# A change to a kernel

A Trainium2 kernel in raw Bass. Each change is traced through the code before it is run; then its result is given, and at the end why.

## The inputs

From the reference program:

~~~python
D_MODEL = 1024
BATCH = 1
SEQ = 512
DEPTH = 2
GRID_W = 64
CTX_LEN = 256
NA_HEADS = 6
NA_DIM = 64
NA_WIN_ROWS = 8
NA_WIN_COLS = 16
MLA_HEADS = 4
MLA_Q_RANK = 256
MLA_KV_RANK = 128
MLA_NOPE = 128
MLA_ROPE = 64
MLA_V = 128
MLA_BLOCK = 128
SWA_HEADS = 6
SWA_KV_HEADS = 2
SWA_DIM = 64
SWA_WINDOW = 128
SWA_BLOCK = 128
N_EXPERTS = 16
EXPERT_FF = 1024
CAPACITY_FACTOR = 2
N_BRANCH = 3
ROPE_BASE = 10000.0
EPS = 1e-6
NA_W = NA_HEADS * NA_DIM
MLA_QK = MLA_NOPE + MLA_ROPE
MLA_W = MLA_HEADS * MLA_V
SWA_W = SWA_HEADS * SWA_DIM
SWA_KV_W = SWA_KV_HEADS * SWA_DIM
IN_SPLITS = (NA_W, NA_W, NA_W, MLA_Q_RANK, MLA_KV_RANK, MLA_ROPE, SWA_W, SWA_KV_W, SWA_KV_W, N_BRANCH * D_MODEL)
D_IN = sum(IN_SPLITS)
kernel_name = 'hybrid_na_mla_swa_ecmoe_dit'
_drawn_inputs = setup_inputs
def setup_inputs(seed: int = 0) -> dict:
    key = jax.random.key(seed)
    ks = jax.random.split(key, 32)
    L, D = DEPTH, D_MODEL
    def nrm(k, shape, scale):
        return jax.random.normal(k, shape, jnp.float32) * scale
    def gain(k, shape):
        return 1.0 + 0.1 * jax.random.normal(k, shape, jnp.float32)
    return {
        'x': nrm(ks[0], (BATCH, SEQ, D), 1.0),
        'c': nrm(ks[1], (BATCH, D), 1.0),
        'ctx': nrm(ks[2], (BATCH, CTX_LEN, D), 1.0),
        'c_ctx': nrm(ks[3], (D,), 1.0),
        'norm1_g': gain(ks[4], (L, D)),
        'norm2_g': gain(ks[5], (L, D)),
        'w_ada': nrm(ks[6], (L, D, 6 * D), 0.5 * D ** -0.5),
        'b_ada': nrm(ks[7], (L, 6 * D), 0.01),
        'w_in': nrm(ks[8], (L, D, D_IN), D ** -0.5),
        'na_q_g': gain(ks[9], (L, NA_DIM)),
        'na_k_g': gain(ks[10], (L, NA_DIM)),
        'na_rpb': nrm(ks[11], (L, NA_HEADS, 2 * NA_WIN_ROWS - 1, 2 * NA_WIN_COLS - 1), 0.5),
        'mla_q_norm': gain(ks[12], (L, MLA_Q_RANK)),
        'mla_w_uq': nrm(ks[13], (L, MLA_Q_RANK, MLA_HEADS * MLA_QK), MLA_Q_RANK ** -0.5),
        'mla_kv_norm': gain(ks[14], (L, MLA_KV_RANK)),
        'mla_w_ukv': nrm(ks[15], (L, MLA_KV_RANK, MLA_HEADS * (MLA_NOPE + MLA_V)), MLA_KV_RANK ** -0.5),
        'mla_q_g': gain(ks[16], (L, MLA_QK)),
        'mla_k_g': gain(ks[17], (L, MLA_QK)),
        'swa_q_g': gain(ks[18], (L, SWA_DIM)),
        'swa_k_g': gain(ks[19], (L, SWA_DIM)),
        'swa_sink': nrm(ks[20], (L, SWA_HEADS), 0.5),
        'w_na_o': nrm(ks[21], (L, NA_W, D), NA_W ** -0.5),
        'w_mla_o': nrm(ks[22], (L, MLA_W, D), MLA_W ** -0.5),
        'w_swa_o': nrm(ks[23], (L, SWA_W, D), SWA_W ** -0.5),
        'w_o': nrm(ks[24], (L, D, D), D ** -0.5),
        'router': nrm(ks[25], (L, D, N_EXPERTS), D ** -0.5),
        'w_gate': nrm(ks[26], (L, N_EXPERTS, D, EXPERT_FF), D ** -0.5),
        'w_up': nrm(ks[27], (L, N_EXPERTS, D, EXPERT_FF), D ** -0.5),
        'w_down': nrm(ks[28], (L, N_EXPERTS, EXPERT_FF, D), EXPERT_FF ** -0.5),
    }
def setup_inputs(seed=0):
    import zlib
    import numpy as np
    out = dict(_drawn_inputs(seed))
    spreads = {}
    factors = {'norm1_g': 6.546,
     'b_ada': 6.248,
     'na_q_g': 8.0,
     'na_k_g': 8.0,
     'na_rpb': 6.832,
     'mla_q_norm': 8.0,
     'mla_kv_norm': 8.0,
     'mla_q_g': 8.0,
     'mla_k_g': 8.0,
     'swa_q_g': 8.0,
     'swa_k_g': 8.0,
     'swa_sink': 8.0}
    for name, (base, spread) in spreads.items():
        noise = np.random.default_rng([zlib.crc32(name.encode()), seed]).standard_normal(out[name].shape)
        drawn = base * np.exp(spread * noise) if base else spread * noise
        out[name] = __import__('jax').numpy.asarray(drawn.astype(out[name].dtype))
    for name, factor in factors.items():
        out[name] = (out[name] * factor).astype(out[name].dtype)
    return out
~~~

## The kernel

This version passes the check below. Parts that the changes do not touch are left out, as marked.

~~~python
from contextlib import ExitStack
import numpy as np
import concourse.bass as bass
from concourse import mybir
F32, F32R = mybir.dt.float32, mybir.dt.float32r
ALU = mybir.AluOpType
ACT = mybir.ActivationFunctionType
AX = mybir.AxisListType
ds = bass.ds
P = 128
GRID_W = 64
NA_HEADS, NA_DIM, NA_WIN_COLS = 6, 64, 16
MLA_HEADS, MLA_Q_RANK, MLA_KV_RANK, MLA_NOPE, MLA_ROPE, MLA_V = 4, 256, 128, 128, 64, 128
MLA_QK = MLA_NOPE + MLA_ROPE
SWA_HEADS, SWA_KV_HEADS, SWA_DIM, SWA_WINDOW = 6, 2, 64, 128
# ... lines 16 to 26 left out
C_SV = C_SK + SWA_KV_HEADS * SWA_DIM
C_GL = C_SV + SWA_KV_HEADS * SWA_DIM
GROUPS = [(C_NAQ, NA_W, False), (C_NAK, NA_W, True), (C_NAV, NA_W, True),
# ... lines 30 to 32 left out
    def __init__(self, eng, sem, base=0):
        self.eng, self.sem, self.base, self.n = eng, sem, base, 0
# ... lines 35 to 38 left out
def constants(S, L):
# ... lines 40 to 52 left out
    c0 = np.clip(col - NA_WIN_COLS // 2, 0, GRID_W - NA_WIN_COLS)
# ... lines 54 to 62 left out
def build(nc, x, c, ctx, c_ctx, norm1_g, norm2_g, w_ada, b_ada, w_in, na_q_g, na_k_g, na_rpb,
          mla_q_norm, mla_w_uq, mla_kv_norm, mla_w_ukv, mla_q_g, mla_k_g, swa_q_g, swa_k_g, swa_sink,
          w_na_o, w_mla_o, w_swa_o, w_o, router, w_gate, w_up, w_down, out, dbg=None, stop=None):
    _, S, D = x.shape
    L = ctx.shape[1]
    DEPTH = w_in.shape[0]
    T = S + L
    NT, NL = T // P, S // P
    KD = D // P
    NM = 6 * KD
    KL, KC = CAPACITY_FACTOR * S // N_EXPERTS, CAPACITY_FACTOR * L // N_EXPERTS
# ... lines 74 to 85 left out
    def sem(stack, name):
        nsem[0] += 1
        stack.sems.append(nc.alloc_semaphore(f"{name}_{nsem[0]}"))
        return stack.sems[-1]
    def sb(stack, name, shape, dtype=F32):
        nsem[0] += 1
        return stack.enter_context(nc.sbuf_tensor(f"{name}_{nsem[0]}", shape, dtype))
# ... lines 93 to 95 left out
    RPBW = 2 * GRID_W - 1
    rpb_pad = nc.dram_tensor("rpb_padded", [DEPTH, GRID_W, NA_HEADS * 15, RPBW], F32, kind="Internal").ap()
    with top:
# ... lines 99 to 107 left out
        ps = top.enter_context(nc.psum_tensor("ps", [P, 8, 512], F32))
        def streams(ctx_too):
            return [(0, 0, S), (1, S, L)][:1 + ctx_too]
        def finish(name):
            return stop == name
        def setup():
            with Scope() as st:
                rows = sb(st, "rows", [P, NT, D])
# ... lines 116 to 120 left out
                def _(sp):
                    sp.dma_start(ident[:], const["ident"]).then_inc(cl, 16)
                    sp.dma_start(crow[0:KD, :], c.rearrange("b (k p) -> (b k) p", p=P)).then_inc(cl, 16)
                    sp.dma_start(crow[KD:2 * KD, :], c_ctx.rearrange("(k p) -> k p", p=P)).then_inc(cl, 16)
                    sp.dma_start(rows[:, 0:NL, :], x[0].rearrange("(t p) d -> p t d", p=P)).then_inc(loaded, 16)
                    sp.dma_start(rows[:, NL:NT, :], ctx[0].rearrange("(t p) d -> p t d", p=P)).then_inc(loaded, 16)
                    sp.dma_start(cos[:].rearrange("p a b -> p (a b)"), const["cos"]).then_inc(cl, 16)
                    sp.dma_start(sin[:].rearrange("p a b -> p (a b)"), const["sin"]).then_inc(cl, 16)
                    sp.wait_ge(cl, 80)
                @block.gpsimd
                def _(pool):
                    nc.gpsimd.memset(ones[:], 1.0).then_inc(ready, 1)
# ... lines 133 to 147 left out
                def _(dve):
                    for k in range(KD):
                        dve.wait_ge(turned, 2 * k + 2)
                        nc.vector.tensor_copy(xT[:, k, 0:S], ps[:, 2 * (k % 2), 0:S]).then_inc(kept_v, 1)
                @block.scalar
                def _(act):
                    act.wait_ge(turned, 1)
                    nc.scalar.activation(cT[:].rearrange("p s k -> p (s k)"), ps[:, 7, 0:2 * KD], ACT.Silu)
                    for k in range(KD):
                        act.wait_ge(turned, 2 * k + 3)
                        nc.scalar.copy(xT[:, k, S:T], ps[:, 2 * (k % 2) + 1, 0:L]).then_inc(kept_a, 1)
        def modulation(l):
            NB = 6 * D // 512
            with Scope() as st:
# ... lines 162 to 164 left out
                wl = [sem(st, f"w_ada_loaded{s}") for s in range(2)]
                vl, mm_done, row_done = sem(st, "vec_loaded"), sem(st, "mod_mm"), sem(st, "mod_row")
# ... lines 167 to 170 left out
                def _(sp):
                    sp.dma_start(vrow[0:NM, :], b_ada[l].rearrange("(k p) -> k p", p=P)).then_inc(vl, 16)
                    sp.dma_start(vrow[NM:NM + KD, :], norm1_g[l].rearrange("(k p) -> k p", p=P)).then_inc(vl, 16)
                    sp.dma_start(vrow[NM + KD:, :], norm2_g[l].rearrange("(k p) -> k p", p=P)).then_inc(vl, 16)
                    for s in range(2):
                        sp.dma_start(wbuf[s][:], wv[:, :, s * 512:(s + 1) * 512]).then_inc(wl[s], 16)
                    with sp.Fori(0, NB // 2 - 1) as i:
                        for s in range(2):
                            sp.wait_ge(mm_done, 2 * i + s + 1)
                            sp.dma_start(wbuf[s][:], wv[:, :, ds((2 * i + s + 2) * 512, 512)]).then_inc(wl[s], 16)
                @block.tensor
                def _(pe):
                    pe.wait_ge(vl, 48)
                    nc.tensor.transpose(ps[:, 4, 0:NM + 2 * KD], vrow[:], ident[0:NM + 2 * KD, 0:NM + 2 * KD]).then_inc(vt, 1)
                    with pe.Fori(0, NB // 2) as i:
                        for s in range(2):
                            pe.wait_ge(wl[s], 16 * i + 16)
# ... lines 188 to 191 left out
                            mm.then_inc(mm_done, 1)
# ... lines 193 to 199 left out
                def _(dve):
# ... lines 201 to 205 left out
                    with dve.Fori(0, NB // 2) as i:
                        for s in range(2):
                            dve.wait_ge(mm_done, 2 * i + s + 1)
# ... lines 209 to 225 left out
        def norm(n, hT, ctx_too, ahead=None):
            W = T if ctx_too else S
            with Scope() as st:
# ... lines 229 to 235 left out
                def _(sp):
                    if ahead:
                        ahead(sp)
                @block.scalar
                def _(act):
                    for k in range(KD):
                        if k >= 2:
                            act.wait_ge(summed, k - 1)
                        nc.scalar.activation(sq[k % 2][:], xT[:, k, 0:W], ACT.Square).then_inc(squared, 1)
# ... lines 245 to 253 left out
                def _(pe):
                    for k in range(KD):
                        pe.wait_ge(squared, k + 1)
                        for s, t0, m in streams(ctx_too):
                            mm = nc.tensor.matmul(ps[:, s, 0:m], ones[:], sq[k % 2][:, t0:t0 + m],
                                                  start=(k == 0), stop=(k == KD - 1))
                        mm.then_inc(summed, 1)
                @block.vector
                def _(dve):
                    dve.wait_ge(summed, KD)
                    for s, t0, m in streams(ctx_too):
                        last = nc.vector.tensor_scalar(rs[:, t0:t0 + m], ps[:, s, 0:m], 1.0 / D, EPS, ALU.mult, ALU.add)
# ... lines 266 to 269 left out
                    for k in range(KD):
                        if k >= 2:
                            dve.wait_ge(done, k - 1)
                        nc.vector.tensor_tensor(tmp[k % 2][:], xT[:, k, 0:W], rs[:], ALU.mult).then_inc(scaled, 1)
        def projection(l, hT, proj, last_layer):
            NK, SLOTS = 2, 2
            with Scope() as st:
                h_hi, h_lo = (sb(st, f"h_{q}", [P, KD, T], F32R) for q in ("hi", "lo"))
                wbuf = [sb(st, f"w_in{s}", [P, NK, 448]) for s in range(SLOTS)]
                w_hi, w_lo = ([sb(st, f"w_in_{q}{s}", [P, NK, 448], F32R) for s in range(SLOTS)] for q in ("hi", "lo"))
                zrow = sb(st, "rpb_rows", [NA_HEADS * 15, DEPTH, RPBW]) if l == 0 else None
                zeroed, padded = sem(st, "rpb_zeroed"), sem(st, "rpb_padded")
                wl = [sem(st, f"w_in_loaded{s}") for s in range(SLOTS)]
                h_hi_made, h_lo_made, w_hi_made, w_lo_made = (sem(st, q) for q in ("h_hi", "h_lo", "w_in_hi", "w_in_lo"))
                multiplied, finished = sem(st, "proj_multiplied"), sem(st, "proj_finished")
                kept = [sem(st, "proj_kept_dve"), sem(st, "proj_kept_act")]
                block = st.enter_context(nc.Block())
                wv = w_in[l].rearrange("(k p) n -> p k n", p=P)
                work = [(g, t) for g in range(len(GROUPS)) for t in range(NT if not last_layer or GROUPS[g][2] else NL)]
                done_by = [sum(w[0] < g for w in work) for g in range(len(GROUPS) + 1)]
                UG = KD // NK
                N = UG * len(GROUPS)
                def unit_done(eng, n):
                    g, u = n // UG, n % UG
                    if u == UG - 1:
                        eng.wait_ge(finished, done_by[g + 1])
                    else:
                        eng.wait_ge(multiplied, g * (UG - 1) + u + 1)
# ... lines 298 to 315 stand in the diff
                    if l == 0:
                        nc.gpsimd.memset(zrow[:], 0.0).then_inc(zeroed, 1)
                @block.tensor
                def _(pe):
                    for n in range(N):
                        g, u = n // UG, n % UG
                        w = GROUPS[g][1]
                        if g == 0:
                            pe.wait_ge(h_hi_made, NK * (u + 1))
                            pe.wait_ge(h_lo_made, NK * (u + 1))
                        pe.wait_ge(w_hi_made, n + 1)
                        pe.wait_ge(w_lo_made, n + 1)
                        for j in range(done_by[g], done_by[g + 1]):
                            t = work[j][1]
                            if u == 0 and j >= 8:
                                pe.wait_ge(kept[j % 2], (j - 8) // 2 + 1)
                            for q in range(NK):
                                k = u * NK + q
                                for h, w_ in ((h_hi, w_hi), (h_hi, w_lo), (h_lo, w_hi)):
                                    mm = nc.tensor.matmul(ps[:, j % 8, 0:w], h[:, k, t * P:(t + 1) * P], w_[n % SLOTS][:, q, 0:w],
                                                          start=(k == 0 and w_ is w_hi and h is h_hi), stop=(k == KD - 1 and h is h_lo))
                            if u == UG - 1:
                                mm.then_inc(finished, 1)
                        if u < UG - 1:
                            mm.then_inc(multiplied, 1)
                def keep(eng, copy, parity, g):
                    for j in range(done_by[g], done_by[g + 1]):
                        if j % 2 == parity:
                            c0, w, _ = GROUPS[g]
                            eng.wait_ge(finished, j + 1)
                            copy(proj[:, work[j][1], c0:c0 + w], ps[:, j % 8, 0:w]).then_inc(kept[parity], 1)
                @block.vector
                def _(dve):
                    for n in range(N):
                        g, w = n // UG, GROUPS[n // UG][1]
                        if g == 0:
                            for k in range(n * NK, (n + 1) * NK):
                                dve.wait_ge(h_hi_made, k + 1)
                                nc.vector.tensor_tensor(h_lo[:, k, :], hT[:, k, :], h_hi[:, k, :].bitcast(F32), ALU.subtract).then_inc(h_lo_made, 1)
                        if n % UG == 1 and g > 0:
                            keep(dve, nc.vector.tensor_copy, 0, g - 1)
                        dve.wait_ge(w_hi_made, n + 1)
                        nc.vector.tensor_tensor(w_lo[n % SLOTS][:, :, 0:w], wbuf[n % SLOTS][:, :, 0:w],
                                                w_hi[n % SLOTS][:, :, 0:w].bitcast(F32), ALU.subtract).then_inc(w_lo_made, 1)
                    keep(dve, nc.vector.tensor_copy, 0, len(GROUPS) - 1)
                @block.scalar
                def _(act):
                    for n in range(N):
                        g, w = n // UG, GROUPS[n // UG][1]
                        if g == 0:
                            for k in range(n * NK, (n + 1) * NK):
                                nc.scalar.copy(h_hi[:, k, :], hT[:, k, :]).then_inc(h_hi_made, 1)
                        if n % UG == 1 and g > 0:
                            keep(act, nc.scalar.copy, 1, g - 1)
                        act.wait_ge(wl[n % SLOTS], 16 * (n // SLOTS + 1))
                        if n >= SLOTS:
                            unit_done(act, n - SLOTS)
                        nc.scalar.copy(w_hi[n % SLOTS][:, :, 0:w], wbuf[n % SLOTS][:, :, 0:w]).then_inc(w_hi_made, 1)
                    keep(act, nc.scalar.copy, 1, len(GROUPS) - 1)
        def statistics(proj, stat, last_layer, ahead):
            full = [(C_NAQ, 64, 12, R_NA), (C_CQ, 256, 1, R_CQ), (C_CKV, 128, 1, R_CKV), (C_KR, 64, 1, R_KR), (C_SQ, 64, 8, R_SW)]
            keys = [(C_NAK, 64, 6, R_NA + 6), (C_CKV, 128, 1, R_CKV), (C_KR, 64, 1, R_KR), (C_SK, 64, 2, R_SW + 6)]
            with Scope() as st:
# ... lines 379 to 383 left out
                def _(sp):
                    ahead(sp)
                @block.scalar
                def _(act):
                    for t in range(NT):
                        if t >= 2:
                            act.wait_ge(summed, t - 1)
                        for c0, w, n, _ in segs[t]:
                            last = nc.scalar.activation(sq[t % 2][:, c0:c0 + n * w], proj[:, t, c0:c0 + n * w], ACT.Square)
                        last.then_inc(squared, 1)
                    act.wait_ge(ch, 4)
                    nc.scalar.activation(stat[:, :, 0:R_KR], stat[:, :, 0:R_KR], ACT.Sqrt).then_inc(root, 1)
                @block.vector
                def _(dve):
# ... lines 398 to 407 left out
                    for r0, r1, w in ((R_NA, R_CQ, 64), (R_CQ, R_CKV, 256), (R_CKV, R_KR, 128)):
                        nc.vector.tensor_scalar(stat[:, :, r0:r1], stat[:, :, r0:r1], 1.0 / w, EPS,
                                                ALU.mult, ALU.add).then_inc(ch, 1)
# ... lines 411 to 577 left out
        def neighbourhood(l, proj, stat, oT, bias, colmask, bl, last_layer):
            nq = NL if last_layer else NT
            keys_of = lambda t: list(range(NT)) if t < NL else list(range(NL, NT))
            with Scope() as st:
# ... lines 582 to 587 left out
                gl, based, gained = (sem(st, q) for q in ("gain_loaded", "bias_ready", "gain_ready"))
                block = st.enter_context(nc.Block())
                U = a.U
                @block.sync
                def _(sp):
                    for n, g in enumerate((na_q_g, na_k_g)):
                        for h in range(2):
                            sp.dma_start(gain[h * 64:(h + 1) * 64, n:n + 1], g[l].rearrange("(d o) -> d o", o=1)).then_inc(gl, 16)
                    sp.wait_ge(gl, 64)
                @block.gpsimd
                def _(pool):
                    pool.wait_ge(bl, 16 + 32 * NA_HEADS)
                    with pool.Fori(0, NA_HEADS // 2) as i:
                        pool.wait_ge(a.maxed, i * U)
                        for h in range(2):
                            last = nc.gpsimd.tensor_tensor(bst[:, h], bias[:, ds(2 * i + h, 1), :].rearrange("p o (j k) -> p (o j) k", k=GRID_W),
                                                           colmask[:].unsqueeze(1).to_broadcast([P, 14, GRID_W]), ALU.add)
                        last.then_inc(based, 1)
# ... lines 606 to 625 left out
                def _(dve):
                    dve.wait_ge(gl, 64)
                    nc.vector.tensor_scalar(gain[:, 0:1], gain[:, 0:1], NA_DIM ** -0.5, None, ALU.mult).then_inc(gained, 1)
                    STEPS = 2 * NL + a.U
# ... lines 630 to 662 left out
        def windowed(l, proj, stat, oT, last_layer):
            nq = NL if last_layer else NT
# ... lines 665 to 667 left out
            with Scope() as st:
# ... lines 669 to 676 left out
                gl = sem(st, "sw_consts_loaded")
                block = st.enter_context(nc.Block())
                U = a.U
                @block.sync
                def _(sp):
                    sp.dma_start(band[:], const["band"]).then_inc(gl, 16)
                    for n, v in enumerate((swa_q_g, swa_k_g)):
                        sp.dma_start(g[n][:], v[l:l + 1, :].to_broadcast([P, 64])).then_inc(gl, 16)
                    sp.dma_start(sink[:], swa_sink[l:l + 1, :].to_broadcast([P, SWA_HEADS])).then_inc(gl, 16)
                    sp.wait_ge(gl, 64)
# ... lines 687 to 712 left out
                def _(dve):
# ... lines 714 to 720 left out
                    STEPS = 2 + 3 * a.U
                    with dve.Fori(0, G) as i:
# ... lines 723 to 730 left out
                        def maximum(hh, t, bank, s):
# ... lines 732 to 736 left out
                            if k:
                                b0 = (k[0] - t + 1) * P
# ... lines 739 to 758 left out
        def latent(l, proj, stat, oT, last_layer):
            nq = NL if last_layer else NT
            keys_of = lambda t: (list(range(NL)) if t < NL else []) + list(range(NL, NT))
            QC = MLA_Q_RANK // P
            with Scope() as st:
# ... lines 764 to 780 left out
                gl, wl, rt, root, upped, unpacked = (sem(st, q) for q in ("mla_consts_loaded", "w_u_loaded", "ranks_turned", "mla_root", "upped", "unpacked"))
# ... lines 782 to 784 left out
                U = a.U
                ctx_kept = lambda q: sum(1 for c in range(q + 1) if c == QC or nq > NL)
                @block.sync
                def _(sp):
# ... lines 789 to 798 left out
                    sp.wait_ge(gl, 16 * (5 + QC))
                @block.tensor
                def _(pe):
# ... lines 802 to 812 left out
                    pe.wait_ge(wl, 32)
                    pe.wait_ge(rk[0], QC + 1)
                    pe.wait_ge(rk[1], ctx_kept(QC))
                    with pe.Fori(0, MLA_HEADS) as i:
# ... lines 817 to 840 left out
                        def scores(hh, t, bank):
                            q0 = slice(t * P, (t + 1) * P)
# ... lines 843 to 848 left out
                def _(dve):
                    pre = Chain(dve, gl, 16 * (5 + QC))
                    dve.wait_ge(gl, 16 * (5 + QC))
# ... lines 852 to 859 left out
                    rope(pre, krope[:], proj[:, :, C_KR:C_SQ].rearrange("p t (o d) -> p t o d", o=1), vst[:, :, 0:64].unsqueeze(2), cg[1], sg[1], NT, 1)\
                        .then_inc(gl, 1)
                    pre.n += 1
                    for q in range(QC + 1):
                        dve.wait_ge(rt, q + 1)
                        b = 2 * (q % 2)
                        if q == QC or nq > NL:
                            nc.vector.tensor_scalar(cT_[:, q, S:T], ps[:, b + 1, 0:L], gain[:, 2 + q:3 + q], None, ALU.mult).then_inc(rk[1], 1)
                    dve.wait_ge(gl, 16 * (5 + QC) + pre.n)
                    dve.wait_ge(rk[1], ctx_kept(QC))
                    STEPS = 7 + a.U
                    with dve.Fori(0, MLA_HEADS) as i:
# ... lines 872 to 885 left out
                        nc.vector.tensor_scalar(r2[:], r2[:], 1.0 / MLA_QK, EPS, ALU.mult, ALU.add).then_inc(root, 1)
# ... lines 887 to 889 left out
                        nc.vector.tensor_tensor(kst[:], kst[:], r2[:, 1].unsqueeze(2).to_broadcast([P, NT, P]), ALU.mult)
                        nc.vector.tensor_tensor(kr, krope[:, :, 0, :], r2[:, 1].unsqueeze(2).to_broadcast([P, NT, 64]), ALU.mult)
                        nc.vector.tensor_tensor(qst, qst, r2[:, 0, 0:nq].unsqueeze(2).to_broadcast([P, nq, MLA_QK]), ALU.mult).then_inc(a.staged, 1)
                        dve.wait_ge(a.staged, 4 * i + 2)
                        rope(chain, qr[:], qst[:, :, P:MLA_QK].unsqueeze(2), part[:, 0:nq], cg[0], sg[0], nq, 1).then_inc(a.staged, 3)
                        for n, (w, x_, bank) in enumerate(((P, kT, 6), (64, krT, 2))):
                            dve.wait_ge(a.q_turned, 4 * i + 2 * n + 2)
                            for c0, m, b in ((0, S, bank), (S, L, bank + 1)):
                                if n == 0:
                                    last = nc.vector.tensor_scalar(x_[:, c0:c0 + m], ps[:, b, 0:m], gain[:, 1:2], None, ALU.mult)
                                else:
                                    last = nc.vector.tensor_copy(x_[:, c0:c0 + m], ps[0:w, b, 0:m])
                            last.then_inc(kept_k, 1)
                        def maximum(hh, t, bank, s):
                            src = ps[:, bank:bank + 2, :].rearrange("p a b -> p (a b)")[:, 0:T] if t < NL else ps[:, bank + 1, 0:L]
                            return nc.vector.tensor_reduce(a.rowmax[:, s, 3:4], src, AX.X, ALU.max, negate=True)
                        a.dve_units(dve, i, chain, maximum)
                        assert chain.n == STEPS, chain.n
                @block.scalar
                def _(act):
                    for q in range(QC + 1):
                        act.wait_ge(rt, q + 1)
                        if q == 0:
                            act.wait_ge(gl, 16 * (5 + QC))
                        nc.scalar.mul(cT_[:, q, 0:S], ps[:, 2 * (q % 2), 0:S], gain[:, 2 + q:3 + q]).then_inc(rk[0], 1)
                    with act.Fori(0, MLA_HEADS) as i:
                        act.wait_ge(upped, 2 * i + 1)
                        for b in range(nq // 2):
                            last = nc.scalar.copy(qst[:, 2 * b:2 * b + 2, :], ps[:, b, 0:2 * MLA_QK].rearrange("p (t w) -> p t w", w=MLA_QK))
                        last.then_inc(unpacked, 1)
                        act.wait_ge(root, 3 * i + 1)
                        nc.scalar.activation(r2[:], r2[:], ACT.Sqrt).then_inc(root, 1)
                        for n, (w, x_, bank) in enumerate(((P, qT, 4), (64, qrT, 0))):
                            act.wait_ge(a.q_turned, 4 * i + 2 * n + 1)
                            for c0, m, b in ((0, S, bank), (S, L, bank + 1))[:1 if nq == NL else 2]:
                                if n == 0:
                                    last = nc.scalar.mul(x_[:, c0:c0 + m], ps[:, b, 0:m], gain[:, 0:1])
                                else:
                                    last = nc.scalar.copy(x_[:, c0:c0 + m], ps[0:w, b, 0:m])
                            last.then_inc(a.qk_kept, 1)
                        a.act_units(act, i, lambda t, bank, s: ps[:, bank:bank + 2, :].rearrange("p a b -> p (a b)")[:, 0:T]
# ... lines 931 to 1002 stand in the diff
                                last = nc.vector.tensor_tensor(m_[:, t0:t0 + m] if b == 0 else prod[:, t0:t0 + m], sig[u % 2][:, t0:t0 + m],
                                                               ps[:, 4 * (u % 2) + 2 + z, 0:m], ALU.mult)
                            if b > 0:
# ... lines 1006 to 1040 stand in the diff
            with Scope() as st:
                wr = sb(st, "router", [P, KD, E])
                aff = sb(st, "affinity", [P, nt, E])
                small = sb(st, "route_small", [P, 2, nt])
                left = sb(st, "left", [E, T])
                top8 = sb(st, "top8", [E, 8])
                zero = sb(st, "zero", [E, S])
                wl, lg, ch, ex, at, hk, ht, kept, pt, zs = (sem(st, q) for q in (
                    "router_loaded", "logits", "route_chain", "aff_exp", "aff_turned", "tokens_kept", "tokens_turned", "aff_kept", "pos_turned", "zeroed"))
                block = st.enter_context(nc.Block())
                @block.sync
                def _(sp):
                    sp.dma_start(wr[:], router[l].rearrange("(k p) e -> p k e", p=P)).then_inc(wl, 16)
                    sp.wait_ge(wl, 16)
                @block.gpsimd
                def _(pool):
                    nc.gpsimd.memset(zero[:], 0.0).then_inc(zs, 1)
                    nc.gpsimd.memset(posm[:], 0.0).then_inc(zs, 1)
                @block.tensor
                def _(pe):
                    pe.wait_ge(wl, 16)
                    for t in range(nt):
# ... lines 1063 to 1087 left out
                def _(act):
                    act.wait_ge(ch, 2)
                    nc.scalar.activation(aff[:], aff[:], ACT.Exp).then_inc(ex, 1)
                    for g in range(2 * nt):
                        act.wait_ge(ht, g + 1)
                        nc.scalar.copy(h2[:, g // 2, (g % 2) * 512:(g % 2 + 1) * 512], ps[:, 2 + g % 4, :]).then_inc(hk, 1)
                @block.vector
                def _(dve):
# ... lines 1096 to 1099 left out
                    nc.vector.tensor_tensor(aff[:], raw, small[:, 0].unsqueeze(2).to_broadcast([P, nt, E]), ALU.subtract).then_inc(ch, 1)
# ... lines 1101 to 1104 left out
                    nc.vector.tensor_tensor(aff[:], aff[:], small[:, 1].unsqueeze(2).to_broadcast([P, nt, E]), ALU.mult).then_inc(ex, 1)
# ... lines 1106 to 1126 left out
        class Ring:
            UNITS, SLOTS = 24, 6
# ... lines 1129 to 1133 left out
            def load(self, sp, l, chunk, q):
                s, j, kh = self.ORDER[q % self.UNITS]
                w = (w_gate, w_up, w_gate, w_up, w_down, w_down)[j]
                half = (0, 0, 1, 1, 0, 1)[j]
                src = w[l].rearrange("e (k p) n -> p (e k) n", p=P)
                sp.dma_start(self.slot[q % self.SLOTS][:], src[:, ds(chunk[2 * s + kh], KD // 2), half * 512:(half + 1) * 512])\
                    .then_inc(self.loaded[q % self.SLOTS], 16)
        def experts(l, ring, h2, posm, posT, affT, ctx_too):
            E = N_EXPERTS
            M = MS if ctx_too else KL
            W = T if ctx_too else S
            zs_ = streams(ctx_too)
            KZ = (KL, KC)
            Q, AHEAD = ring.UNITS, 3
            with Scope() as st:
                slots, slot_of = sb(st, "slots", [P, KL]), sb(st, "slot_of", [P, 2])
                sel = sb(st, "pick_pair", [E, 2 * MS])
                w_hi, w_lo = ([sb(st, f"w_{q}{s}", [P, KD // 2, 512], F32R) for s in range(AHEAD)] for q in ("hi", "lo"))
                oh = [sb(st, f"one_hot{z}", [P, (S, L)[z] // P, 2, KZ[z]]) for z, _, _ in zs_]
                xg_hi, xg_lo = (sb(st, f"gathered_{q}", [P, KD, 2, M], F32R) for q in ("hi", "lo"))
                act_ = [sb(st, f"hidden{s}", [M, FF]) for s in range(2)]
                aT_hi, aT_lo = ([sb(st, f"hidden_T_{q}{s}", [P, FF // P, M], F32R) for s in range(2)] for q in ("hi", "lo"))
# ... lines 1156 to 1159 left out
                xg_hi_made, xg_lo_made, w_hi_made, w_lo_made = (sem(st, "moe_" + q) for q in ("xg_hi", "xg_lo", "w_hi", "w_lo"))
                multiplied, silued, hidden, turned = (sem(st, "moe_" + q) for q in ("multiplied", "silued", "hidden", "turned"))
                aT_hi_made, aT_lo_made, y_act, y_dve = (sem(st, "moe_" + q) for q in ("aT_hi", "aT_lo", "y_act", "y_dve"))
                spread, aff_copied, scatter, scattered, added = (sem(st, "moe_" + q) for q in ("spread", "aff_copied", "scatter", "scattered", "added"))
# ... lines 1164 to 1178 left out
                def _(sp):
                    sp.dma_start(slots[:], const["slots"]).then_inc(consts, 16)
                    sp.dma_start(slot_of[:], const["slot_of"]).then_inc(consts, 16)
                    def load(i, q):
                        sp.wait_ge(w_lo_made, Q * i + q - ring.SLOTS + 1)
                        ring.load(sp, l, [2 * KD * i + c * KD // 2 for c in range(4)], q)
# ... lines 1185 to 1190 left out
                def _(pool):
                    def prepare(i, end):
                        pool.wait_ge(spread, i)
                        for z, _, _ in zs_:
                            k, c0 = KZ[z], 2 * KL * z
                            last = nc.gpsimd.tensor_copy(sel[:, c0:c0 + 2 * k].rearrange("e (a b) -> e a b", b=k),
                                                         ident[0:E, ds(2 * i, 2)].unsqueeze(2).to_broadcast([E, 2, k]))
                        last.then_inc(picked, 1)
                    pairs(pool, prepare)
                @block.tensor
                def _(pe):
# ... lines 1202 to 1246 left out
                    def pair(i, end):
                        for q in range(Q):
# ... lines 1249 to 1251 left out
                            if q == 17:
                                turn(i, 1)
                                pe.wait_ge(picked, i + 1)
                                for z, t0, m in zs_:
                                    w = 2 * KZ[z]
                                    c0 = 2 * KL * z
# ... lines 1258 to 1278 left out
                def _(dve):
                    def split(i, q):
                        dve.wait_ge(w_hi_made, Q * i + q + 1)
                        nc.vector.tensor_tensor(w_lo[q % AHEAD][:], ring.slot[q % ring.SLOTS][:], w_hi[q % AHEAD][:].bitcast(F32),
                                                ALU.subtract).then_inc(w_lo_made, 1)
# ... lines 1284 to 1337 left out
                    def add(i, n):
                        z, t0, m, d = order[n]
                        dve.wait_ge(scattered, i * NS + n + 1)
                        nc.vector.scalar_tensor_tensor(xT[:, d, t0:t0 + m], ps[:, n % 4, 0:m], modT[:, 5 * KD + d, z:z + 1],
                                                       xT[:, d, t0:t0 + m], ALU.mult, ALU.add).then_inc(added, 1)
# ... lines 1343 to 1349 left out
                def _(act):
                    def round_(i, q):
                        act.wait_ge(ring.loaded[q % ring.SLOTS], 16 * (Q // ring.SLOTS * i + q // ring.SLOTS + 1))
                        if q >= AHEAD:
                            act.wait_ge(multiplied, Q * i + q - AHEAD + 1)
                        nc.scalar.copy(w_hi[q % AHEAD][:], ring.slot[q % ring.SLOTS][:]).then_inc(w_hi_made, 1)
# ... lines 1356 to 1387 left out
        def store():
            with Scope() as st:
                rows = sb(st, "out_rows", [P, NL, D])
# ... lines 1391 to 1394 left out
                def _(pe):
                    for j in range(2 * NL):
                        if j >= 4:
                            pe.wait_ge(kept[j % 2], (j - 4) // 2 + 1)
                        for q in range(4):
                            mm = nc.tensor.transpose(ps[:, j % 4, q * P:(q + 1) * P], xT[:, 4 * (j % 2) + q, (j // 2) * P:(j // 2 + 1) * P], ident[:])
                        mm.then_inc(turned, 1)
# ... lines 1402 to 1406 left out
                def _(dve):
                    keep(dve, nc.vector.tensor_copy, 0)
                @block.scalar
                def _(act):
                    keep(act, nc.scalar.copy, 1)
                @block.sync
                def _(sp):
                    for t in range(NL):
                        for parity in range(2):
                            sp.wait_ge(kept[parity], t + 1)
                        sp.dma_start(out[0, t * P:(t + 1) * P, :], rows[:, t, :]).then_inc(stored, 16)
                    sp.wait_ge(stored, 16 * NL)
        setup()
        for l in range(DEPTH):
            last = l == DEPTH - 1
            modulation(l)
            with Scope() as mixed:
                mT = None
                with Scope() as mixers:
                    hT = sb(mixers, "hT", [P, KD, T])
                    oT = sb(mixers, "oT", [P, 10, T])
# ... lines 1428 to 1440 left out
                    mT = sb(mixers, "mT", [P, KD, T])
# ... lines 1442 to 1472 left out
~~~

## The check

Each version is built for the chip and then run in the instruction-level simulator with its race detector on. The run must end, and the outputs must be finite and agree with the reference within bounds. A version can fail by a data race, a semaphore race, a deadlock, NaN or inf, wrong values, a read of memory that it has not written, or a refusal by the build. The simulator fills memory that was never written with NaN and refuses most reads of bytes that still belong to an earlier tile.

## Change 1, to the kernel above

~~~diff
--- before.py
+++ after.py
@@ -298,18 +298,20 @@
                 @block.sync
                 def _(sp):
                     for n in range(N):
+                        if n == 4 and l == 0:
+                            sp.wait_ge(zeroed, 1)
+                            for m in range(DEPTH):
+                                sp.dma_start(zrow[:, m, 48:79], na_rpb[m].rearrange("h r c -> (h r) c")).then_inc(padded, 16)
+                        if n == 8 and l == 0:
+                            sp.wait_ge(padded, 16 * DEPTH)
+                            for m in range(DEPTH):
+                                sp.dma_start(rpb_pad[m].rearrange("q r c -> r q c"), zrow[:, m].unsqueeze(1).to_broadcast([NA_HEADS * 15, GRID_W, RPBW])).then_inc(padded, 16)
                         g, u = n // UG, n % UG
                         c0, w, _ = GROUPS[g]
                         if n >= SLOTS:
                             sp.wait_ge(w_lo_made, n - SLOTS + 1)
                         sp.dma_start(wbuf[n % SLOTS][:, :, 0:w], wv[:, u * NK:(u + 1) * NK, c0:c0 + w]).then_inc(wl[n % SLOTS], 16)
                     if l == 0:
-                        sp.wait_ge(zeroed, 1)
-                        for n in range(DEPTH):
-                            sp.dma_start(zrow[:, n, 48:79], na_rpb[n].rearrange("h r c -> (h r) c")).then_inc(padded, 16)
-                        sp.wait_ge(padded, 16 * DEPTH)
-                        for n in range(DEPTH):
-                            sp.dma_start(rpb_pad[n].rearrange("q r c -> r q c"), zrow[:, n].unsqueeze(1).to_broadcast([NA_HEADS * 15, GRID_W, RPBW])).then_inc(padded, 16)
                         sp.wait_ge(padded, 32 * DEPTH)
                 @block.gpsimd
                 def _(pool):
@@ -931,72 +933,102 @@
                                     if t < NL else ps[:, bank + 1, 0:L], oT)
         def merge(l, hT, oT, mT, ctx_too):
             W = T if ctx_too else S
-            CW = 256
             rows = ((w_na_o, 0, 3), (w_mla_o, 6, 4), (w_swa_o, 3, 3))
+            RAW, SPLIT = 3, 2
             with Scope() as st:
-                wg = [sb(st, f"w_gate_logits{s}", [P, 3, KD, CW]) for s in range(2)]
-                wy = [sb(st, f"w_branch{s}", [P, 10, CW]) for s in range(2)]
+                h_hi, h_lo = (sb(st, f"hm_{q}", [P, KD, W], F32R) for q in ("hi", "lo"))
+                wg = [sb(st, f"w_gates{s}", [P, KD, P]) for s in range(RAW)]
+                w_hi, w_lo = ([sb(st, f"w_gates_{q}{s}", [P, KD, P], F32R) for s in range(SPLIT)] for q in ("hi", "lo"))
+                wy = [sb(st, f"w_branch{s}", [P, 10, P]) for s in range(2)]
                 sig = [sb(st, f"gate{s}", [P, W]) for s in range(2)]
                 prod = sb(st, "gated", [P, W])
-                wl = [sem(st, f"w_merge_loaded{s}") for s in range(2)]
+                gl = [sem(st, f"w_gates_loaded{s}") for s in range(RAW)]
+                yl = [sem(st, f"w_branch_loaded{s}") for s in range(2)]
+                h_hi_made, h_lo_made, w_hi_made, w_lo_made = (sem(st, "merge_" + q) for q in ("h_hi", "h_lo", "w_hi", "w_lo"))
                 logits, ys, sigs, gated, ch = (sem(st, q) for q in ("logits", "branch_out", "gates", "gated", "merge_chain"))
                 block = st.enter_context(nc.Block())
-                LOADS = 7
-                UN = 2 * 2 * 3
-                units = [(s, dc, b) for s in range(2) for dc in range(2) for b in range(3)]
+                UN = 2 * 3
+                NI = KD // 2
+                units = [(dc, b) for dc in range(2) for b in range(3)]
                 @block.sync
                 def _(sp):
-                    def load(s, c0):
-                        for b in range(3):
-                            sp.dma_start(wg[s][:, b], w_in[l].rearrange("(k p) n -> p k n", p=P)[:, :, ds(C_GL + b * D + c0, CW)]).then_inc(wl[s], 16)
-                        for w, q0, nq in rows[:2]:
-                            sp.dma_start(wy[s][:, q0:q0 + nq], w[l].rearrange("(k p) n -> p k n", p=P)[:, :, ds(c0, CW)]).then_inc(wl[s], 16)
-                        for g in range(2):
-                            sp.dma_start(wy[s][g * 64:(g + 1) * 64, 3:6],
-                                         w_swa_o[l].rearrange("(g j d) n -> g d j n", g=2, d=64)[g][:, :, ds(c0, CW)]).then_inc(wl[s], 16)
-                    for s in range(2):
-                        load(s, s * CW)
-                    with sp.Fori(0, D // CW // 2 - 1) as i:
-                        for s in range(2):
-                            sp.wait_ge(ys, i * UN + 6 * (s + 1))
-                            load(s, (2 * i + 2 + s) * CW)
+                    def load(i, u):
+                        dc, b = units[u]
+                        n = i * UN + u
+                        c0 = i * 2 * P + dc * P
+                        if b == 0:
+                            if not isinstance(i, int):
+                                sp.wait_ge(ys, n - 3)
+                            for w, q0, nq in rows[:2]:
+                                sp.dma_start(wy[dc][:, q0:q0 + nq], w[l].rearrange("(k p) n -> p k n", p=P)[:, :, ds(c0, P)]).then_inc(yl[dc], 16)
+                            for g in range(2):
+                                sp.dma_start(wy[dc][g * 64:(g + 1) * 64, 3:6],
+                                             w_swa_o[l].rearrange("(g j d) n -> g d j n", g=2, d=64)[g][:, :, ds(c0, P)]).then_inc(yl[dc], 16)
+                        if not isinstance(i, int) or u >= RAW:
+                            sp.wait_ge(w_lo_made, n - RAW + 1)
+                        sp.dma_start(wg[u % RAW][:], w_in[l].rearrange("(k p) n -> p k n", p=P)[:, :, ds(C_GL + b * D + c0, P)]).then_inc(gl[u % RAW], 16)
+                    for u in range(UN):
+                        load(0, u)
+                    with sp.Fori(1, NI) as i:
+                        for u in range(UN):
+                            load(i, u)
                 @block.tensor
                 def _(pe):
-                    with pe.Fori(0, D // CW // 2) as i:
-                        for u, (s, dc, b) in enumerate(units):
-                            if u % 6 == 0:
-                                pe.wait_ge(wl[s], 16 * LOADS * i + 16 * LOADS)
-                            pe.wait_ge(gated, i * UN + u - 1 if u >= 1 else i * UN)
+                    with pe.Fori(0, NI) as i:
+                        for u, (dc, b) in enumerate(units):
+                            n = i * UN + u
+                            pe.wait_ge(gated, n - 1 if u >= 1 else n)
+                            pe.wait_ge(w_hi_made, n + 1)
+                            pe.wait_ge(w_lo_made, n + 1)
                             b0 = 4 * (u % 2)
+                            for k in range(KD):
+                                if u == 0:
+                                    pe.wait_ge(h_hi_made, k + 1)
+                                    pe.wait_ge(h_lo_made, k + 1)
+                                for w, h in ((w_hi, h_hi), (w_hi, h_lo), (w_lo, h_hi)):
+                                    for z, t0, m in streams(ctx_too):
+                                        mm = nc.tensor.matmul(ps[:, b0 + z, 0:m], w[u % SPLIT][:, k, :], h[:, k, t0:t0 + m],
+                                                              start=(k == 0 and w is w_hi and h is h_hi), stop=(k == KD - 1 and w is w_lo))
+                            mm.then_inc(logits, 1)
+                            if b == 0:
+                                pe.wait_ge(yl[dc], 64 * i + 64)
+                            _, q0, nq = rows[b]
                             for z, t0, m in streams(ctx_too):
-                                for k in range(KD):
-                                    mm = nc.tensor.matmul(ps[:, b0 + z, 0:m], wg[s][:, b, k, dc * P:(dc + 1) * P], hT[:, k, t0:t0 + m],
-                                                          start=(k == 0), stop=(k == KD - 1))
-                            mm.then_inc(logits, 1)
-                            _, q0, n = rows[b]
-                            for z, t0, m in streams(ctx_too):
-                                for q in range(n):
-                                    mm = nc.tensor.matmul(ps[:, b0 + 2 + z, 0:m], wy[s][:, q0 + q, dc * P:(dc + 1) * P], oT[:, q0 + q, t0:t0 + m],
-                                                          start=(q == 0), stop=(q == n - 1))
+                                for q in range(nq):
+                                    mm = nc.tensor.matmul(ps[:, b0 + 2 + z, 0:m], wy[dc][:, q0 + q, :], oT[:, q0 + q, t0:t0 + m],
+                                                          start=(q == 0), stop=(q == nq - 1))
                             mm.then_inc(ys, 1)
                 @block.scalar
                 def _(act):
-                    with act.Fori(0, D // CW // 2) as i:
+                    for k in range(KD):
+                        nc.scalar.copy(h_hi[:, k, :], hT[:, k, 0:W]).then_inc(h_hi_made, 1)
+                    with act.Fori(0, NI) as i:
                         for u in range(UN):
-                            act.wait_ge(logits, i * UN + u + 1)
-                            act.wait_ge(gated, i * UN + u - 1 if u >= 1 else i * UN)
+                            n = i * UN + u
+                            act.wait_ge(gl[u % RAW], 16 * (UN // RAW * i + u // RAW + 1))
+                            act.wait_ge(logits, n - 1 if u >= 1 else n)
+                            nc.scalar.copy(w_hi[u % SPLIT][:], wg[u % RAW][:]).then_inc(w_hi_made, 1)
+                            act.wait_ge(logits, n + 1)
+                            act.wait_ge(gated, n - 1 if u >= 1 else n)
                             for z, t0, m in streams(ctx_too):
                                 last = nc.scalar.activation(sig[u % 2][:, t0:t0 + m], ps[:, 4 * (u % 2) + z, 0:m], ACT.Sigmoid)
                             last.then_inc(sigs, 1)
                 @block.vector
                 def _(dve):
-                    STEPS = 8
-                    with dve.Fori(0, D // CW // 2) as i:
+                    for k in range(KD):
+                        dve.wait_ge(h_hi_made, k + 1)
+                        nc.vector.tensor_tensor(h_lo[:, k, :], hT[:, k, 0:W], h_hi[:, k, :].bitcast(F32), ALU.subtract).then_inc(h_lo_made, 1)
+                    STEPS = 4
+                    with dve.Fori(0, NI) as i:
                         chain = Chain(dve, ch, i * STEPS)
-                        for u, (s, dc, b) in enumerate(units):
+                        def split(u):
+                            dve.wait_ge(w_hi_made, i * UN + u + 1)
+                            nc.vector.tensor_tensor(w_lo[u % SPLIT][:], wg[u % RAW][:], w_hi[u % SPLIT][:].bitcast(F32), ALU.subtract).then_inc(w_lo_made, 1)
+                        def gate(u):
+                            dc, b = units[u]
                             dve.wait_ge(sigs, i * UN + u + 1)
                             dve.wait_ge(ys, i * UN + u + 1)
-                            m_ = mT[:, ds((2 * i + s) * 2 + dc, 1), :].rearrange("p o t -> p (o t)")
+                            m_ = mT[:, ds(2 * i + dc, 1), :].rearrange("p o t -> p (o t)")
                             if b > 0:
                                 dve.wait_ge(gated, i * UN + u)
                             for z, t0, m in streams(ctx_too):
@@ -1006,35 +1038,79 @@
                                 chain.link(last)
                                 last = nc.vector.tensor_tensor(m_[:, 0:W], m_[:, 0:W], prod[:], ALU.add)
                             last.then_inc(gated, 1)
+                        for u in range(UN):
+                            split(u)
+                            if u >= 1:
+                                gate(u - 1)
+                        gate(UN - 1)
                         assert chain.n == STEPS
         def output_projection(l, mT, ctx_too):
+            W = T if ctx_too else S
+            RAW, SPLIT = 3, 2
             with Scope() as st:
-                w = sb(st, "w_o", [P, KD, D])
-                wl, mm_done, added = sem(st, "w_o_loaded"), sem(st, "w_o_mm"), sem(st, "w_o_added")
+                m_hi, m_lo = (sb(st, f"m_{q}", [P, KD, W], F32R) for q in ("hi", "lo"))
+                w = [sb(st, f"w_o{s}", [P, KD, P]) for s in range(RAW)]
+                w_hi, w_lo = ([sb(st, f"w_o_{q}{s}", [P, KD, P], F32R) for s in range(SPLIT)] for q in ("hi", "lo"))
+                wl = [sem(st, f"w_o_loaded{s}") for s in range(RAW)]
+                m_hi_made, m_lo_made, w_hi_made, w_lo_made = (sem(st, "w_o_" + q) for q in ("m_hi", "m_lo", "w_hi", "w_lo"))
+                multiplied, added = sem(st, "w_o_multiplied"), sem(st, "w_o_added")
                 block = st.enter_context(nc.Block())
                 @block.sync
                 def _(sp):
-                    sp.dma_start(w[:], w_o[l].rearrange("(k p) n -> p k n", p=P)).then_inc(wl, 16)
-                    sp.wait_ge(wl, 16)
+                    for d in range(KD):
+                        if d >= RAW:
+                            sp.wait_ge(w_lo_made, d - RAW + 1)
+                        sp.dma_start(w[d % RAW][:], w_o[l].rearrange("(k p) n -> p k n", p=P)[:, :, d * P:(d + 1) * P]).then_inc(wl[d % RAW], 16)
                 @block.tensor
                 def _(pe):
-                    pe.wait_ge(wl, 16)
                     for d in range(KD):
                         if d >= 2:
                             pe.wait_ge(added, d - 1)
-                        for z, t0, m in streams(ctx_too):
-                            for k in range(KD):
-                                mm = nc.tensor.matmul(ps[:, 2 * (d % 2) + z, 0:m], w[:, k, d * P:(d + 1) * P], mT[:, k, t0:t0 + m],
-                                                      start=(k == 0), stop=(k == KD - 1))
-                        mm.then_inc(mm_done, 1)
+                        pe.wait_ge(w_hi_made, d + 1)
+                        pe.wait_ge(w_lo_made, d + 1)
+                        for k in range(KD):
+                            if d == 0:
+                                pe.wait_ge(m_hi_made, k + 1)
+                                pe.wait_ge(m_lo_made, k + 1)
+                            for w_, x in ((w_hi, m_hi), (w_hi, m_lo), (w_lo, m_hi)):
+                                for z, t0, m in streams(ctx_too):
+                                    mm = nc.tensor.matmul(ps[:, 2 * (d % 2) + z, 0:m], w_[d % SPLIT][:, k, :], x[:, k, t0:t0 + m],
+                                                          start=(k == 0 and w_ is w_hi and x is m_hi), stop=(k == KD - 1 and w_ is w_lo))
+                        mm.then_inc(multiplied, 1)
+                @block.scalar
+                def _(act):
+                    def round_(d):
+                        act.wait_ge(wl[d % RAW], 16 * (d // RAW + 1))
+                        if d >= SPLIT:
+                            act.wait_ge(multiplied, d - SPLIT + 1)
+                        nc.scalar.copy(w_hi[d % SPLIT][:], w[d % RAW][:]).then_inc(w_hi_made, 1)
+                    for k in range(KD):
+                        nc.scalar.copy(m_hi[:, k, :], mT[:, k, 0:W]).then_inc(m_hi_made, 1)
+                        if k in (3, 4):
+                            round_(k - 3)
+                    for d in range(SPLIT, KD):
+                        round_(d)
                 @block.vector
                 def _(dve):
-                    for d in range(KD):
-                        dve.wait_ge(mm_done, d + 1)
+                    def add(d):
+                        dve.wait_ge(multiplied, d + 1)
                         for z, t0, m in streams(ctx_too):
                             last = nc.vector.scalar_tensor_tensor(xT[:, d, t0:t0 + m], ps[:, 2 * (d % 2) + z, 0:m],
                                                                   modT[:, 2 * KD + d, z:z + 1], xT[:, d, t0:t0 + m], ALU.mult, ALU.add)
                         last.then_inc(added, 1)
+                    def split(d):
+                        dve.wait_ge(w_hi_made, d + 1)
+                        nc.vector.tensor_tensor(w_lo[d % SPLIT][:], w[d % RAW][:], w_hi[d % SPLIT][:].bitcast(F32), ALU.subtract).then_inc(w_lo_made, 1)
+                    for k in range(KD):
+                        dve.wait_ge(m_hi_made, k + 1)
+                        nc.vector.tensor_tensor(m_lo[:, k, :], mT[:, k, 0:W], m_hi[:, k, :].bitcast(F32), ALU.subtract).then_inc(m_lo_made, 1)
+                        if k in (3, 4):
+                            split(k - 3)
+                    for d in range(SPLIT, KD):
+                        split(d)
+                        add(d - SPLIT)
+                    for d in range(KD - SPLIT, KD):
+                        add(d)
         def route(l, h2T, h2, posm, posT, affT, ctx_too):
             nt = NT if ctx_too else NL
             E = N_EXPERTS
~~~

### Trace

1. The diff, hunk by hunk.
 - projection, sync: the rpb loads into `zrow` move from after the loop to n == 4, the rpb_pad stores to n == 8; the final `wait_ge(padded, 32 * DEPTH)` stays. Touches `zeroed`, `padded`, `zrow`, `rpb_pad`.
 - merge: chunks of 128 columns, hi/lo F32R splits of `hT` and gate weights; new `h_hi/h_lo`, `wg` (3 slots), `w_hi/w_lo` (2), `wy` (2), semaphores `gl`, `yl`, `*_made`; banks 4*(u%2)+{0,1} logits and +{2,3} branch.
 - output_projection: the same split for `mT` and `w_o`, banks 2*(d%2)+z, `multiplied`, `added`.

2. rpb move. `zeroed` reaches 1 from the gpsimd memset, which waits on nothing printed. At n=4, `wait_ge(zeroed, 1)` precedes both loads, which write columns 48:79 of distinct m. At n=8, `wait_ge(padded, 32)` with DEPTH=2: can other increments meet it? Only the two loads have been issued on `padded`, so 32 means both complete. The stores follow and bring 64, and the closing wait is 64. The inner variable is m, so n is not clobbered; N is 4 × groups, above 8 with at least three groups printed. The move is sound.

3. merge, sync first trip, i=0 (int). u=0: b=0, no ys wait, four DMAs on yl[0] (rows[:2] gives 2, g gives 2) = 64; wg[0] on gl[0]. u=1 and 2: gl[1], gl[2]. u=3: b=0, dc=1: yl[1] gets 64; then wait w_lo_made ≥ 3-3+1 = 1, wg[0] again. u=4 waits 2, u=5 waits 3.
 Fori 1..4, i=1, u=0: n=6; wait ys ≥ 3: wy[0] is used by units 0..2, whose ys increments are 1..3, so the refill is safe. u=3: n=9, ys ≥ 6: wy[1] used by units 3..5. Safe. wg: n=6 waits w_lo_made ≥ 4, unit 3, the last user of slot 0 (6-3=3).

4. Does w_lo_made also cover the ScalarE read of wg? The split of unit u waits `w_hi_made` ≥ n+1, so w_lo_made implies the copy completed.

5. gl counts. Slot u%3 takes two loads per i. ScalarE waits 16*(2i + u//3 + 1): u=0,i=0: 16; u=3: 32; i=1,u=0: 48. Two DMAs on one semaphore in flight: the second load of a slot is issued only after w_lo_made of the earlier unit, which follows its load's completion. So each 16 is unambiguous. yl: the four DMAs are waited for as a whole 64i+64; the next batch is issued after ys that came after that wait. Unambiguous.

6. Tensor engine, i=0, u=0: gated ≥ 0; w_hi_made ≥ 1, w_lo_made ≥ 1; then h waits per k. Within u==0, the h waits recur in later trips as constants already met. u=1: gated ≥ n-1 = 0. u=2: gated ≥ 1: banks 0..3 were used by unit 0, read by sig and gate of unit 0; gated 1 covers both since gate waits sigs. i=1,u=0: gated ≥ 6, though n-1 = 5 suffices: stricter. Does strictness deadlock? Gate(5) of i=0 is issued by dve at the end of trip 0 (`gate(UN - 1)`), before split(0) of trip 1. It needs sigs 6 from ScalarE's trip 0 and ys 6 from the PE's trip 0. Fine.

7. The cross-engine order for deadlock. ScalarE u: wait gl, logits ≥ n-1, copy w_hi, wait logits ≥ n+1, gated ≥ n-1, sigmoid. DVE: split(u), then gate(u-1). PE unit u needs w_hi and w_lo of u. u=0: ScalarE copies h (8), w_hi(0); DVE h_lo (8), split(0); PE logits 1, ys 1; ScalarE sigmoid(0), then w_hi(1) (logits ≥ 0); DVE split(1), gate(0); PE unit 1 needs gated ≥ 0. ScalarE waits logits 2, gated ≥ 0. u=2: ScalarE w_hi(2) needs logits ≥ 1; sigmoid gated ≥ 1. DVE gate(0) comes after split(1), which needs only w_hi(1). i=1,u=0: ScalarE waits logits ≥ 6, met after sigmoid(5). It then needs w_hi(6); DVE gate(5) needs sigs 6, ys 6. PE then gated 6. The SP at n=6 needs ys 3 and w_lo_made 4, both earlier. No cycle.

8. w_hi slot reuse: unit u overwrites u%2, last read by PE unit u-2 in the logits matmuls; logits ≥ n-1 is that unit's. For w_lo, DVE waits w_hi_made n+1, which the ScalarE issues after logits n-1. Does UN=6 being even keep n%2 = u%2? Yes, and 6%3=0 for RAW.

9. sig slot: sigmoid(u) overwrites sig[u%2] read by gate(u-2), gated ≥ n-1 covers it. At u=0 it waits gated ≥ n, covering n. prod: written at b>0; it waits `gated ≥ i*UN+u`, the previous gate, which at b=2 is the add that reads prod and at b=1 comes after any such add. Chain: b=1,2 for two dc = 4 links, STEPS=4 agrees, if link advances by one as the old 8 for 8 suggests; Chain itself is left out. The nested closures `split`/`gate` use chain and i of the Fori body; the local `dc, b` in gate feed the `b == 0`, `b > 0` tests. `m_` offset ds(2*i+dc): i to 3, dc 1 → 7, of KD=8. Right, since c0 = i*256 + dc*128.

10. c0 symbolic: `ds(C_GL + b * D + c0, P)`, with last c0 = 3*256+128 = 896, +128 = 1024. In range. For i=0 ints, ds with ints is the same call.

11. PSUM accumulation in merge: start for k=0, w_hi, h_hi on each z: both z banks receive start, each a distinct bank (b0, b0+1). The order w_hi·h_hi, w_hi·h_lo, w_lo·h_hi interleaves two banks, one group each; the Trainium skill's PSUM page says groups conflict only in a shared bank × quadrant. Stop comes at k=7, w_lo. `w is w_hi` compares lists, distinct objects. Operands are both F32R, written by engines as F32R, as projection does with the same pairing of tiles. m is 512 or 256, within one bank.

12. Does merge start with stray PSUM state? Its matmuls touch banks 0..7 after the block of the earlier phase; each `nc.Block()` is a separate region, and the old merge used the same banks.

13. Space of merge. Per partition, T=768: h_hi+h_lo 2×8×768×4 = 49152; wg 3×4096 = 12288; w_hi/w_lo 4×4096 = 16384; wy 2×10×512 = 10240; sig 6144; prod 3072; total 97280. Old: wg 2×3×8×256×4 = 49152; wy 2×10240 = 20480; sig 6144; prod 3072; total 78848. Growth 18432. With hT 24576, oT 10×3072 = 30720, mT 24576: 177152. Permanent: xT 24576 → 201728. The limit is about 208 KiB, so about 11,100 remain for modT, cos, sin, ident, ones, cT and whatever mixers keep. ident 512, ones 512, modT 48×2×4 = 384 give 1408; cos/sin are [P,a,b], probably 6 tiles × 32 or so each ≤ 1536 each: about 3 KiB more. So 206 KB of about 212,800. Is `proj` or a Ring live there? Lines 1428 to 1440 are left out, and Ring slots (6×8 KiB) would overflow; the old version with 183296 plus 49152 would have overflowed already, so Ring is not live. Proj (many KB) likewise could not be: it is [P,6,~2500] at about 59 KB. A residue of roughly 6 KB stands for unseen tiles; the total cannot be formed exactly.

14. output_projection: m_hi/m_lo 49152, w 12288, splits 16384 = 77824 against the old 32768. The `mT` is in mixers, `mT = None` outside; even with hT and oT live that is 19456 below merge. Fits if merge fits.

15. output_projection loads: d=3 waits w_lo_made ≥ 1, d=7 waits 5; wl[d%3] counts 16*(d//3+1), each slot's next load follows its earlier split. ScalarE: m_hi 0..3, round 0 after k=3, round 1 after k=4; d ≥ 2 waits multiplied ≥ d-1, unit d-2, last reader of slot d%2. DVE: m_lo 0..3, split(0), k=4, split(1), then split(d), add(d-2). PE d=2 waits added ≥ 1; add(0) follows split(2), which needs w_hi(2), needing multiplied 1. No cycle. Banks 0..3: added ≥ d-1 covers unit d-2. xT per d is written by add once, with no overlap.

16. Is any load unawaited at block end? Every wl/gl load is awaited by ScalarE, yl by PE. mT's last writes reach gated 24 without an explicit wait, as block end separates phases; the old code ended likewise with the last gate.

17. Values: dropping only the lo·lo product keeps near-fp32 accuracy, the same three products as `projection`. ctx_too False gives W=512; h tiles are [P,KD,W] and `hT[:, k, 0:W]` matches; streams has one entry.

18. Weighing: ordering, counts and PSUM groups all close. The riskiest new access is the refill of `wy[dc]` under branch matmuls, closed by `sp.wait_ge(ys, n - 3)`. The remaining doubt is merge's SBUF total, with several KB to spare on what is printed. The forecast is a pass.

Verdict before the run: it passes the check (chance of passing: 84 in 100).

### Result

The version passed the check.

## Why change 1 passed

A near version deadlocked:

~~~text
DeadlockException: Deadlock detected!
simulate(): machine quiescent with 19 timeline(s) still parked — deadlock:
  core 0 I-4895: parked on SemWait { wait: SyncWait { sync_type: semaphore, id: 106, ant_name: Some("w_o_w_lo_241"), wait_mode: sem_ge_imm, wait_value: Some(3), wait_reg: None }, receive_overhead_ns: 0 }
  core 0 I-4945: parked on SemWait { wait: SyncWait { sync_type: semaphore, id: 103, ant_name: Some("w_o_m_hi_238"), wait_mode: sem_ge_imm, wait_value: Some(6), wait_reg: None }, receive_overhead_ns: 12 }
[cut]
~~~

From that version to this one:

~~~diff
--- before.py
+++ after.py
@@ -1080,13 +1080,15 @@
                 @block.scalar
                 def _(act):
-                    for n in range(KD + SPLIT):
-                        if n < KD:
-                            nc.scalar.copy(m_hi[:, n, :], mT[:, n, 0:W]).then_inc(m_hi_made, 1)
-                        if n >= SPLIT:
-                            d = n - SPLIT
-                            act.wait_ge(wl[d % RAW], 16 * (d // RAW + 1))
-                            if d >= SPLIT:
-                                act.wait_ge(multiplied, d - SPLIT + 1)
-                            nc.scalar.copy(w_hi[d % SPLIT][:], w[d % RAW][:]).then_inc(w_hi_made, 1)
+                    def round_(d):
+                        act.wait_ge(wl[d % RAW], 16 * (d // RAW + 1))
+                        if d >= SPLIT:
+                            act.wait_ge(multiplied, d - SPLIT + 1)
+                        nc.scalar.copy(w_hi[d % SPLIT][:], w[d % RAW][:]).then_inc(w_hi_made, 1)
+                    for k in range(KD):
+                        nc.scalar.copy(m_hi[:, k, :], mT[:, k, 0:W]).then_inc(m_hi_made, 1)
+                        if k in (3, 4):
+                            round_(k - 3)
+                    for d in range(SPLIT, KD):
+                        round_(d)
                 @block.vector
                 def _(dve):
~~~

It holds because ScalarE makes all eight `m_hi` pieces before any wait on `multiplied`. That is the place in `output_projection` where the near version broke.

The tensor engine's unit d=0 needs `pe.wait_ge(m_hi_made, k + 1)` up to 8 before `multiplied` becomes 1. Inside the `m_hi` loop, `if k in (3, 4): round_(k - 3)` runs only rounds 0 and 1, where `d >= SPLIT` is false. Rounds 2 to 7 stand after the loop, in `for d in range(SPLIT, KD)`.

The near version mixed them. At n=4 it made the fifth piece and then ran d=2, which waits for `multiplied` ≥ 1. The sixth piece stood behind that wait in ScalarE's program order, so `multiplied` could never rise. The message fits: I-4945 is parked on `w_o_m_hi_238` ≥ 6 with five made, likely at k=5 on the tensor or vector engine. I-4895, parked on `w_o_w_lo_241` ≥ 3, is likely the sync engine at d=5, since only splits 0 and 1 had run. ScalarE's own parked wait is not among the printed lines.

The deciding rule comes from the code: a wait may not precede, on one engine, the increments its own release needs.

On a chip. No chip run of this version is shown, and a pass in the simulator leaves that open.

The trace in hindsight. The forecast was right. Step 15 decided it for `output_projection`: "d ≥ 2 waits multiplied ≥ d-1", with rounds 0 and 1 placed after k=3 and k=4. It took the chain back to "needing multiplied 1" but did not go on to the eight `m_hi` copies behind that increment, which is where the near version stopped. Step 13 rested on left-out lines for the constant tiles and `proj`, whose "~2500" columns were a guess and too high (the entries of `IN_SPLITS` before the gate logits sum to 2240, about 54 KB, which would not have fitted beside the old merge either), and step 9 on the hidden `Chain`. The result settles that the SBUF total fits and that the chain count agrees.

To carry over. When a change interleaves operand splits with slot-reuse waits on one engine, check that every piece the first consumer unit needs is issued before the first wait on that consumer's completion.
